# A change to a kernel

A Trainium2 kernel in raw Bass. Each change is traced through the code before it is run; then its result is given, and at the end why.

## The inputs

From the reference program:

~~~python
D_MODEL = 1024
BATCH = 1
SEQ = 256
DEPTH = 2
CTX_LEN = 256
GRID_W = 64
HEAD_DIM = 64
ROPE_THETA = 10000.0
Q_BLOCK = 128
A_HEADS = 8
A_KV_HEADS = 2
W_HEADS = 8
W_KV_HEADS = 2
WINDOW = 128
SSM_HEADS = 16
SSM_HEAD_DIM = 64
SSM_INNER = SSM_HEADS * SSM_HEAD_DIM
SSM_GROUPS = 2
SSM_STATE = 128
SSM_CONV = 3
SSM_CONV_CH = SSM_INNER + 2 * SSM_GROUPS * SSM_STATE
SSM_CHUNK = 128
N_BRANCH = 3
IN_SPLITS = (A_HEADS * HEAD_DIM, A_KV_HEADS * HEAD_DIM, A_KV_HEADS * HEAD_DIM,
             W_HEADS * HEAD_DIM, W_KV_HEADS * HEAD_DIM, W_KV_HEADS * HEAD_DIM,
             SSM_INNER, SSM_CONV_CH, 2 * SSM_HEADS, N_BRANCH * D_MODEL)
IN_PROJ_WIDTH = sum(IN_SPLITS)
N_EXPERTS = 64
TOP_K = 8
N_EXPERT_GROUPS = 8
TOPK_GROUPS = 4
D_EXPERT = 256
D_SHARED = 256
ROUTED_SCALE = 2.5
MOE_BLOCK = 128
EPS = 1e-6
kernel_name = 'hybrid_gqa_ssd_swa_moe_dit'
~~~

The reference program's inputs, by name, type and shape:

~~~text
x: float32 [1, 256, 1024]
c: float32 [1, 1024]
ctx: float32 [1, 256, 1024]
c_ctx: float32 [1024]
w_ada: float32 [2, 1024, 6144]
b_ada: float32 [2, 6144]
g_mix_pre: float32 [2, 1024]
g_mix_post: float32 [2, 1024]
g_ffn_pre: float32 [2, 1024]
g_ffn_post: float32 [2, 1024]
w_in: float32 [2, 1024, 7200]
g_q_a: float32 [2, 64]
g_k_a: float32 [2, 64]
sink_w: float32 [2, 8]
ssm_conv_w: float32 [2, 3, 1536]
ssm_conv_b: float32 [2, 1536]
ssm_dt_bias: float32 [2, 2, 16]
ssm_a_log: float32 [2, 2, 16]
ssm_d: float32 [2, 16]
ssm_norm: float32 [2, 1024]
w_br_a: float32 [2, 512, 1024]
w_br_w: float32 [2, 512, 1024]
w_br_s: float32 [2, 1024, 1024]
w_out: float32 [2, 1024, 1024]
w_router: float32 [2, 1024, 64]
b_router: float32 [2, 64]
we_gate: float32 [2, 64, 1024, 256]
we_up: float32 [2, 64, 1024, 256]
we_down: float32 [2, 64, 256, 1024]
ws_gate: float32 [2, 1024, 256]
ws_up: float32 [2, 1024, 256]
ws_down: float32 [2, 256, 1024]
~~~

## The kernel

This version passes the check below. Parts that the changes do not touch are left out, as marked.

~~~python
import numpy as np
from contextlib import ExitStack
import concourse.bass as bass
from concourse import mybir
F32 = mybir.dt.float32
ALU = mybir.AluOpType
ACT = mybir.ActivationFunctionType
AX = mybir.AxisListType
P = 128
D = 1024
KD = D // P
DEPTH = 2
LAT_TILES, CTX_TILES = 2, 2
TILES = LAT_TILES + CTX_TILES
TOK = TILES * P
SEG = LAT_TILES * P
HD = 64
HEADS, KV = 8, 2
GQ = HEADS // KV
SH, SP_, SG, SN = 16, 64, 2, 128
SI = SH * SP_
CONV_T = 12
N_EXP, D_EXP = 64, 256
# ... lines 24 to 27 left out
TOP_K = 8
I32, U32 = mybir.dt.int32, mybir.dt.uint32
BLOCKS = TOK // P
NONE = float(TOK)
ROW = D + 2 * N_EXP
HALF = P // 2
STATIC = 4
SINGLES = (13, 8)
UNITS, UNITS_FROM = 6, 13
PAIRS_FROM, QUARTER_FROM = 35, 61
ALONE_COL, PAIRS_COL, MIXED_COL, TWICE_COL = 18, 27, 40, 42
TWICE = (STATIC, None)
XG_SLOTS, Y_SLOTS, W_SLOTS = 3, (3, 2), 6
ROW_SLOTS = 5
QUAD_FROM = 36
SPREADS = 3
ROUNDS = (P // TOP_K, HALF // TOP_K)
# ... lines 45 to 47 left out
LATE = QUAD_FROM // 2 + (N_EXP - QUAD_FROM) // 4
# ... lines 49 to 51 left out
X0 = 3
NCH = 512
# ... lines 54 to 59 left out
QUADS, QCOLS = 4, 32
DT_COLS = 2 * SH
QUARTERS = 4
FIRST_ON_ACT = ((6, 1), (7, 0), (7, 1))
GATHERED = 16 * (QUARTERS + 1)
X_GATHERED = 32
LOOP_SEMS = ("x_step", "x_gath", "x_scat", "x_weights", "x_staged")
C_ID, C_UT, C_LT, C_NA, C_NB, C_COS, C_SIN, C_TRI8, C_IOTA, C_TOKV, C_KROW, C_KCOL, C_THR, C_EID, C_COL, C_ONE, C_MOD, C_QUARTER, C_END = (
    0, 128, 256, 384, 512, 640, 768, 896, 960, 1025, 1029, 1093, 1094, 1102, 1103, 1107, 1108, 1109, 1110)
def build_steps(l):
    if l == 0:
        def unit(u):
            a = UNITS_FROM + 4 * (u - 1) if u else 0
            return [((a, a + 1), (3, 1), (0, 0), u), ((a + 1, a + 2), (2, 2), (1, 0), UNITS + u), ((a + 3, a + 2), (3, 1), (0, 2), 2 * UNITS + u)]
# ... lines 74 to 78 left out
        order = unit(0)
# ... lines 80 to 85 left out
        order = [pair(0), pair(2)]
# ... lines 87 to 91 left out
    slot, steps = {}, []
    for ranks, cuts, firsts, col in order:
        for r in ranks:
            slot.setdefault(r, SLOT_ORDER[l][len(slot) % len(SLOT_ORDER[l])])
        steps.append((ranks, tuple(slot[r] for r in ranks), cuts, firsts, col))
    assert len(slot) == N_EXP
    return steps
STEPS = tuple(build_steps(l) for l in range(DEPTH))
def moe_steps(l):
    return STEPS[l]
def loaded_in(l, i):
    ranks, slots = STEPS[l][i][:2]
# ... lines 104 to 106 left out
def row_cuts(cuts):
    w = P // QUARTERS
    return [slice(sum(cuts[:j]) * w, sum(cuts[:j + 1]) * w) for j in range(len(cuts))]
# ... lines 110 to 180 left out
def build(nc, a, cst_d, out):
# ... lines 182 to 184 left out
    before = BEFORE
    ctx = ExitStack()
    with ctx:
# ... lines 188 to 208 left out
        def sem(name):
            name = instance(name)[0]
            if name not in sems:
                sems[name] = ctx.enter_context(nc.semaphore(name))
            return sems[name]
        def stage(name, value):
            return sem(name), value + instance(name)[1]
# ... lines 216 to 228 left out
        mT = at("mT", [P, KD, TOK], r_bc)
        cst = at("cst", [P, C_END], region(C_END * 4))
# ... lines 231 to 280 left out
        xg = [at(f"xg{i}", [P, ROW], o) for i, o in enumerate((r_t + D * 4, r_xs + D * 4, r_xs + D * 4 + ROW * 4))]
        ysb = [at(f"ysb{i}", [P, D], o) for i, o in enumerate((r_bc + 2 * D * 4, r_bc + 3 * D * 4, r_xs))]
        spread = at("spread", [P, SPREADS, SEG], r_xs)
        xgT = at("xgT", [P, 2, KD, P], r_bc)
# ... lines 285 to 288 left out
        tsb = at("tsb", [N_EXP, HALF + TOK], r_rt)
# ... lines 290 to 292 left out
        ext = at("ext", [P, TILES, 2 * N_EXP], r_rt + 4864)
        xoh = at("xoh", [N_EXP, BLOCKS, N_EXP], r_rt + 4864)
        gix8 = at("gix8", [P, BLOCKS * N_EXP], r_rt + 5888)
        gi = at("gi", [P, 56], r_rt + 6912, I32)
        gi8 = at("gi8", [P, 56], r_rt + 7136)
        keys_ = at("keys", [N_EXP, N_EXP], r_rt + 7360)
        sstg = at("sstg", [P, W_SLOTS], r_rt + 7616, I32)
        wst = at("wst", [P, W_SLOTS], r_rt + 7648)
# ... lines 301 to 319 left out
        tsbq = at("tsbq", [N_EXP, QUARTERS, QUARTERS, P // QUARTERS], r_mvf)
        giq = at("giq", [P, QUARTERS, 50], r_mvf + KD * N_EXP * 4, I32)
# ... lines 322 to 337 left out
        ps = ctx.enter_context(nc.psum_tensor("ps", [P, 8, NCH], F32))
# ... lines 339 to 345 left out
        UT, LT = cst[:, C_UT:C_UT + P], cst[:, C_LT:C_LT + P]
# ... lines 347 to 377 left out
        def list_column(l, i):
            ranks, _, _, firsts, c = moe_steps(l)[i]
            if firsts[0] == QUARTERS:
                c = N_EXP + ranks[0]
                return gix[:, c:c + 1], gix8[:, c:c + 1]
            return gi[:, c:c + 1], gi8[:, c:c + 1]
# ... lines 384 to 438 left out
        def ring_source(j):
            l, kind, n = jobs[j]
            rows = lambda w, c: w[:, c:c + NCH].rearrange("(k p) n -> p k n", p=P)
# ... lines 442 to 454 left out
        def parts(j):
# ... lines 456 to 466 left out
            def mark(self, ins, s=None):
                s = s if s is not None else self.own
                self.n[s.name] = self.n.get(s.name, 0) + 1
                ins.then_inc(s, 1)
            def run(self, ins, s=None):
                s = s if s is not None else self.own
                self.mark(ins, s)
                self.eng.wait_ge(s, self.n[s.name])
        block = ctx.enter_context(nc.Block())
        @block.sync
        def _(sp):
            def load_ring(j):
                if j >= RING:
                    sp.wait_ge(*last_use(j - RING))
                src = ring_source(j)
# ... lines 482 to 497 left out
            for l in range(DEPTH):
# ... lines 499 to 507 left out
                steps = moe_steps(l)
                user = {}
                for i in range(len(steps)):
                    ranks, slots = [[z[j] for z in loaded_in(l, i)] for j in range(2)]
# ... lines 512 to 539 left out
                sp.wait_ge(*stage(f"mm_down_{l}", len(steps)))
                with sp.Fori(0, extra_groups(l)) as o:
                    with sp.If(o * XG < n):
                        with sp.Fori(0, XG) as k:
                            j = o * XG + k
                            with sp.If(j < n):
                                e = sp.value_load(xl[0:1, bass.ds(j + X_EXPERT, 1)], min_val=0, max_val=N_EXP - 1)
                                sp.wait_ge(sem(f"x_step_{l}"), j * XSTEPS + (X0 - XSTEPS + 9))
                                for i, w in enumerate(expert(l, e)):
                                    load_weight(2, i, w, D if i == 2 else D_EXP, sem(f"x_weights_{l}"))
                                sp.wait_ge(sem(f"x_step_{l}"), j * XSTEPS + (X0 + 9))
                                sp.sem_inc(sem("sync_passed"), 1)
# ... lines 552 to 555 left out
        def _(pool):
            def rows(dst, src):
                pool.dma_start(dst, src).then_inc(param, 16)
            def dispatch(l):
# ... lines 560 to 566 left out
                for i in range(2):
                    pool.wait_ge(*stage(f"h_written{i}_{l}", 16 * nt // 2))
                pool.wait_ge(*stage(f"mm_wT_{l}", 1))
                for i in range(XG_SLOTS):
                    nc.gpsimd.memset(xg[i][:, :], 0.0).then_inc(sem(f"rows_zeroed_{l}"), 1)
                pool.wait_ge(*stage(f"ev_ext_{l}", 1))
                pool.dma_start((hs_d if l else he_d).rearrange("(t p) n -> p t n", p=P), ext[:, 0:nt, 0:N_EXP if l else 2 * N_EXP]).then_inc(sem(f"ext_written_{l}"), 16)
                pool.wait_ge(*stage(f"ext_written_{l}", 16))
                pool.wait_ge(*stage(f"rows_zeroed_{l}", XG_SLOTS))
                pool.wait_ge(*stage(f"indices_{l}", 1))
                steps = moe_steps(l)
                def gather(i):
                    if i >= XG_SLOTS:
                        pool.wait_ge(*rows_turned(l, i - XG_SLOTS))
                        pool.wait_ge(*stage(f"staged_{l}", i - XG_SLOTS + 1))
                    if l == 0 and i:
                        pool.wait_ge(*stage("indices_0", 2 if i < 3 else 3))
                    if steps[i][3][0] == QUARTERS or l and len(steps[i][0]) == 1:
                        pool.wait_ge(*stage(f"all_indices_{l}", 1))
                    pool.sem_inc(sem("pool_passed"), 1)
                    c = steps[i][4]
                    for t in range(QUARTERS):
                        pool.indirect_dma_start(out=xg[i % XG_SLOTS][:, t * (D // QUARTERS):(t + 1) * (D // QUARTERS)], out_offset=None,
                                                in_=hq_d.rearrange("t (q n) -> (t q) n", q=QUARTERS),
                                                in_offset=bass.IndirectOffsetOnAxis(ap=giq[:, t, c:c + 1], axis=0),
                                                bounds_check=QUARTERS * nt * P - 1, oob_is_err=False).then_inc(sem(f"gath{i % XG_SLOTS}_{l}"), 16)
                    pool.indirect_dma_start(out=xg[i % XG_SLOTS][:, D:D + N_EXP if l else ROW], out_offset=None, in_=hs_d if l else he_d,
                                            in_offset=bass.IndirectOffsetOnAxis(ap=list_column(l, i)[0], axis=0),
                                            bounds_check=nt * P - 1, oob_is_err=False).then_inc(sem(f"gath{i % XG_SLOTS}_{l}"), 16)
                def scatter(i):
# ... lines 597 to 599 left out
                    pool.sem_inc(sem("pool_passed"), 1)
                    pool.indirect_dma_start(out=y_d, out_offset=bass.IndirectOffsetOnAxis(ap=sstg[:, w:w + 1], axis=0),
                                            in_=ysb[i % Y_SLOTS[0]][:, :], in_offset=None,
                                            bounds_check=nt * P * TOP_K - 1, oob_is_err=False).then_inc(sem(f"scat{i % Y_SLOTS[0]}_{l}"), 16)
                ahead = XG_SLOTS + 1
# ... lines 605 to 611 left out
                pool.wait_ge(*stage(f"mm_down_{l}", len(steps)))
# ... lines 613 to 670 left out
            def mod_store(m):
                rows_ = slice(0 if m else 32, 48)
# ... lines 673 to 675 left out
            def mod_load(m, part):
                if part == 0:
                    pool.wait_ge(sem("mod_written"), 16 * sets_with(m))
                lo, hi = (0, 4 * D) if part == 0 else (4 * D, 6 * D)
# ... lines 680 to 724 left out
        def _(pe):
            def mms(o, pairs, start=True, stop=True):
                for i, (lt, rh) in enumerate(pairs):
                    last = nc.tensor.matmul(o, lt, rh, start=start and i == 0, stop=stop and i == len(pairs) - 1)
                return last
            def transposes(bank, ins):
                for i, blk in enumerate(ins):
                    last = nc.tensor.transpose(ps[:, bank, i * P:(i + 1) * P], blk, ident)
# ... lines 733 to 737 left out
            for l in range(DEPTH):
                nt = out_tiles[l]
                def mod_chunk(m, n):
                    w, ready = chunk(m // 2, f"ada{m % 2}", n)
                    pe.wait_ge(*ready)
                    bank = 7 - n % 2 if m == 0 else 7
# ... lines 744 to 746 left out
                    for k in range(KD):
                        j = k % QUADS
                        last = nc.tensor.matmul(ps[j * QCOLS:j * QCOLS + 2, bank, :], cT[:, k::8], w[:, k, :], start=k < QUADS, stop=k >= KD - QUADS)
# ... lines 750 to 768 left out
                def norm_tile(half, t, l=l):
                    kind = f"norm{half}"
                    pe.wait_ge(*stage(f"hn_{kind}_{l}", t + 1))
                    for b in range(2):
# ... lines 773 to 775 left out
                        cols = [slice(4 * b + i, D, KD) if half else slice((4 * b + i) * P, (4 * b + i + 1) * P) for i in range(4)]
# ... lines 777 to 793 left out
                def conv_transposes(ct):
# ... lines 795 to 797 left out
                    src = cu[:, ct % 2, :] if ct < 8 else bcc[:, ct - 8, :]
# ... lines 799 to 953 left out
                def outputs(u):
                    t, g = u // SG, u % SG
                    pe.wait_ge(*stage(f"masked_{l}", u + 1))
                    for p in range(4):
                        for i in range(2):
                            for h in (2 * p, 2 * p + 1):
                                c = (g * 8 + h) * HD
                                rows_, w = ((xs[:, t, c:c + HD], pup), (xdb[:, u % 2, h * HD:(h + 1) * HD], pex))[i]
                                m = nc.tensor.matmul(ps[h % 2 * HD:(h % 2 + 1) * HD, 5, p * P:(p + 1) * P], rows_, w[u % 2][:, h, :], start=i == 0, stop=i == 1)
                    m.then_inc(sem(f"mm_y_{l}"), 1)
                def turned_back(u):
                    last = nt * SG - 1
# ... lines 966 to 989 left out
                for bn in range(6):
# ... lines 991 to 999 left out
                    src = [(oT, 0, 4), (oT, 4, 4), (ysT, 0, 8)][b]
# ... lines 1001 to 1032 left out
                ahead = 1 if nt > 2 else 0
# ... lines 1034 to 1066 left out
                mms(ps[e64, 0, 320:321], [(rtr[:, 8, t, :], cst[:, C_ONE:C_ONE + 1]) for t in range(nt)]).then_inc(sem(f"mm_counts_{l}"), 1)
# ... lines 1068 to 1074 left out
                mms(ps[0:1, 0, 384:448], [(cst[e64, C_EID:C_EID + 1], perm[:, :])])
                mms(ps[e64, 0, 448:449], [(perm[:, :], stat[e64, 1, 0:1])])
                mms(ps[e64, 0, 449:450], [(perm[:, :], cst[e64, C_EID:C_EID + 1])]).then_inc(sem(f"mm_order_{l}"), 1)
                pe.wait_ge(*stage(f"ev_wT_{l}", 1))
                if l == 0:
                    pe.wait_ge(*stage(f"chosen_{l}", 1))
                for t in range(nt):
                    m = mms(ps[:, 3, t * P:t * P + N_EXP], [(wtt[:, t * P:(t + 1) * P], perm[:, :])])
                    if l == 0:
                        m = mms(ps[:, 3, t * P + N_EXP:(t + 1) * P], [(mkt[:, t * P:(t + 1) * P], cumr[:, :])])
# ... lines 1085 to 1102 stand in the diff
                        m = transposes(b, [xg[slot][:, 4 * b + c:D:KD] for c in range(4)])
                    return m
                def gate_up(par, tiles_, bank=2, ks=range(KD)):
                    for k in ks:
                        for s, rows in tiles_:
                            m = nc.tensor.matmul(ps[rows, bank, :].rearrange("p (a n) -> p a n", a=2), xgT[:, par, k, rows],
# ... lines 1109 to 1119 left out
                def do_gu(i):
                    pe.wait_ge(*stage(f"ev_xv_{l}", i + 1))
# ... lines 1122 to 1133 left out
                def do_down(i):
                    pe.wait_ge(*stage(f"ev_hT_{l}", i + 1))
                    if i:
                        pe.wait_ge(*stage(f"ev_ya_{l}", i))
                        pe.wait_ge(*stage(f"ev_yv_{l}", i))
                    for s in steps[i][1]:
                        pe.wait_ge(*stage(f"down_loaded{s}_{l}", 16 * loads_until(l, s, i)))
                    down(i % 2, tiles_of(i)).then_inc(sem(f"mm_down_{l}"), 1)
# ... lines 1142 to 1150 left out
                def list_products(i, early):
                    if i == 3 - early:
                        pe.wait_ge(*stage(f"flags_{l}", 1))
                        bank = list_bank(l, 6)
# ... lines 1155 to 1162 left out
                    if i == LIST_STEP[l]:
                        pe.wait_ge(*stage(f"all_listed_{l}", 1))
                        bank = list_bank(l, 7)
                        for b in range(nt):
                            nc.tensor.transpose(ps[:, bank, b * N_EXP:(b + 1) * N_EXP], tsb[:, HALF + b * P:HALF + (b + 1) * P], i64)
                        quarter_places(bank, nt).then_inc(sem(f"mm_all_lists_{l}"), 1)
# ... lines 1169 to 1177 left out
                def rows_weighted(i):
                    pe.wait_ge(*stage(f"staged_{l}", i + 1))
# ... lines 1180 to 1186 left out
                if l == 0:
                    first_products(0)
                    last_products(0)
                for i in range(len(steps)):
                    if l == 0:
# ... lines 1192 to 1200 stand in the diff
                        if last:
                            first_sums(i - 1)
                            last_sum(i - 1)
                        do_gu(i)
                        if i and not last:
# ... lines 1206 to 1208 left out
                        if i and not last:
# ... lines 1210 to 1216 left out
                with pe.Fori(0, extra_groups(l)) as o:
                    with pe.If(o * XG < n):
                        with pe.Fori(0, XG) as k:
                            i = o * XG + k
                            with pe.If(i < n):
                                xstep = sem(f"x_step_{l}")
                                pe.wait_ge(sem(f"x_gath_{l}"), i * X_GATHERED + X_GATHERED)
                                pe.wait_ge(xstep, i * XSTEPS + (X0 + 1))
                                x_transposes(0).then_inc(xstep, 1)
                                pe.wait_ge(xstep, i * XSTEPS + (X0 + 3))
                                pe.wait_ge(sem(f"x_weights_{l}"), i * 48 + 48)
                                gate_up(0, [(2, slice(0, P))]).then_inc(xstep, 1)
                                pe.wait_ge(xstep, i * XSTEPS + (X0 + 6))
                                transposes(3, [hsg[:, 0, c::2] for c in range(2)]).then_inc(xstep, 1)
                                pe.wait_ge(xstep, i * XSTEPS + (X0 + 8))
                                down(0, [(2, slice(0, P))]).then_inc(xstep, 1)
                                if l:
                                    pe.wait_ge(xstep, i * XSTEPS + (X0 + 10))
# ... lines 1235 to 1237 left out
                for t in range(0 if l else nt):
                    if t:
                        pe.wait_ge(*stage(f"combined_{l}", 3 * t))
                    for j in range(2):
                        rows_, landed = row_piece(l, t, 2 * j)
# ... lines 1243 to 1254 left out
        def _(act):
# ... lines 1256 to 1262 left out
            for l in range(DEPTH):
                nt = out_tiles[l]
                def end():
                    act.wait_ge(do.own, do.n.get(do.own.name, 0))
                    act.sem_inc(phase, 1)
# ... lines 1268 to 1289 left out
                def norm_turned(half, t, l=l):
                    for b in range(2):
                        u = 2 * t + b
                        act.wait_ge(*stage(f"mm_norm{half}_{l}", u + 1))
                        if half == 0 and l:
                            s = 0 if t < LAT_TILES else 1
                            for i in range(4):
                                k = 4 * b + i
                                ins = nc_a.activation(hT[:, k, t * P:(t + 1) * P], ps[:, u % 2, i * P:(i + 1) * P], ACT.Identity,
# ... lines 1299 to 1306 left out
                def post_tile(name, t, src, junk_):
                    if name == "post":
                        act.wait_ge(*(stage(f"mm_sum_{l}", len(moe_steps(l))) if l else stage(f"combined_{l}", 3 * (t + 1))))
                    rows_ = routed_sum(t) if l and name == "post" else src[:, t, :]
# ... lines 1311 to 1354 left out
                def evac_qT(t):
                    nonlocal e
                    for ty in range(2):
                        for part in range(2):
# ... lines 1359 to 1363 left out
                            if part == 0:
                                ins = nc_a.activation(qT[:, ty, :, t * P:(t + 1) * P], ps[:, e % 4, :].rearrange("p (h n) -> p h n", n=P), ACT.Copy)
                            else:
                                ins = nc_a.activation(kT[:, ty, t * P:(t + 1) * P], ps[:, e % 4, 0:P], ACT.Copy)
# ... lines 1368 to 1427 left out
                def backward_sources(u):
                    t, g = u // SG, u % SG
                    for h in range(8):
                        ins = nc_a.activation(mvb[:, h, :], LT, ACT.Copy, scale=dts[:, 1, 1, t, g * 8 + h:g * 8 + h + 1])
# ... lines 1432 to 1578 left out
        def _(dve):
            do = Steps(dve, sem("dve_order"))
# ... lines 1581 to 1583 left out
            for l in range(DEPTH):
                nt = out_tiles[l]
                def end():
                    dve.sem_inc(phase, 1)
# ... lines 1588 to 1801 left out
                for s, d, t in scan_steps(l):
# ... lines 1803 to 1810 left out
                    if s < 3:
                        dve.wait_ge(*stage(f"mm_state_{l}", ns + 1))
                        bank = 2 + 2 * (ns % 2)
# ... lines 1814 to 1864 left out
                for t in range(nt):
                    for g in range(SG):
                        yy = y[:, t, g * NCH:(g + 1) * NCH]
                        ins = v.tensor_scalar(yy, yy, stat[:, 2, 2 * t + g:2 * t + g + 1], None, ALU.mult)
# ... lines 1869 to 1936 left out
                do.run(v.tensor_tensor(R(9), R(8), cst[:, C_TOKV:C_TOKV + nt].unsqueeze(2).to_broadcast([P, nt, N_EXP]), ALU.mult), sem(f"masks_{l}"))
# ... lines 1938 to 1940 left out
                do.run(v.scalar_tensor_tensor(R(10), R(10), ROUTED_SCALE, G(41, 42).to_broadcast([P, nt, N_EXP]), ALU.mult, ALU.mult), sem(f"shares_{l}"))
# ... lines 1942 to 1957 left out
                else:
                    do.mark(ranks_known)
                    do.run(v.tensor_scalar(cumr[:, :], cst[e64, C_IOTA:C_IOTA + N_EXP], rank, None, ALU.is_gt), sem(f"ranked_{l}"))
# ... lines 1961 to 1965 left out
                do.run(v.tensor_copy(xl[0:1, ORDER:ORDER + N_EXP], ps[0:1, 0, 384:448]), sem(f"order_ready_{l}"))
                do.run(v.tensor_copy(sorted2, ps[e64, 0, 448:450]))
                do.run(v.tensor_tensor(stat[e64, 0, 0:BLOCKS], stat[e64, 1, 3:4].to_broadcast([N_EXP, BLOCKS]),
                                       cst[e64, C_THR + l * BLOCKS:C_THR + (l + 1) * BLOCKS], ALU.is_gt), sem(f"flags_{l}"))
                def list_round(r, s=None):
# ... lines 1971 to 1990 stand in the diff
                place_rows = row_cuts((1,) * QUARTERS)
                def form(quarters, rows_, last=None):
                    for qs, cols, blocks, ranks in quarters:
                        to, src = giq[:, qs, cols], by_quarter[:, blocks, ranks]
                        do.mark(to_rows(to, src))
                    for n, (q, cols, block_, ranks) in enumerate(rows_):
                        rows = place_rows[q]
                        ins = v.tensor_scalar(gi[rows, cols], by_quarter[rows, block_, ranks], -1.0, NONE, ALU.mult, ALU.add)
                        do.mark(ins, sem(f"indices_{l}") if n == len(rows_) - 1 and last else None)
                q4, ab, cd, abc, one_, by4 = slice(0, 4), slice(0, 2), slice(2, 4), slice(0, 3), slice(3, 4), 4
                if l == 0:
                    def unit(j, cols, lo, hi, last):
                        rk = lambda k: slice(lo + k, hi, by4)
                        if j == 0:
                            form([(abc, cols, abc, rk(0)), (one_, cols, slice(0, 1), rk(1))], [(q, cols, q, rk(0)) for q in range(3)] + [(3, cols, 0, rk(1))], last)
                        elif j == 1:
                            form([(ab, cols, slice(1, 3), rk(1)), (cd, cols, ab, rk(2))],
                                 [(0, cols, 1, rk(1)), (1, cols, 2, rk(1)), (2, cols, 0, rk(2)), (3, cols, 1, rk(2))], last)
                        else:
# ... lines 2010 to 2015 stand in the diff
                    form([(q4, cols, q4, rk)], [(q, cols, q, rk) for q in range(QUARTERS)])
                    cols, even, odd = slice(PAIRS_COL, MIXED_COL), slice(PAIRS_FROM, QUARTER_FROM, 2), slice(PAIRS_FROM + 1, QUARTER_FROM, 2)
                    form([(ab, cols, ab, even), (cd, cols, ab, odd)], [(q, cols, q % 2, odd if q // 2 else even) for q in range(QUARTERS)])
                    cols, a_, b_ = slice(MIXED_COL, MIXED_COL + 1), slice(PAIRS_FROM - 2, PAIRS_FROM - 1), slice(QUARTER_FROM, QUARTER_FROM + 1)
                    form([(abc, cols, abc, a_), (one_, cols, slice(0, 1), b_)], [(q, cols, q, a_) for q in range(3)] + [(3, cols, 0, b_)])
                    cols, a_, b_, c_ = slice(MIXED_COL + 1, MIXED_COL + 2), *(slice(r, r + 1) for r in (PAIRS_FROM - 1, QUARTER_FROM + 1, QUARTER_FROM + 2))
                    form([(ab, cols, ab, a_), (slice(2, 3), cols, slice(0, 1), b_), (one_, cols, slice(0, 1), c_)],
                         [(0, cols, 0, a_), (1, cols, 1, a_), (2, cols, 0, b_), (3, cols, 0, c_)], True)
                else:
                    cols, even, odd = slice(0, QUAD_FROM // 2), slice(0, QUAD_FROM, 2), slice(1, QUAD_FROM, 2)
                    form([(ab, cols, ab, even), (cd, cols, ab, odd)], [(q, cols, q % 2, odd if q // 2 else even) for q in range(QUARTERS)])
                    cols = slice(QUAD_FROM // 2, LATE)
                    do.mark(to_rows(giq[:, :, cols], by_quarter[:, 0, QUAD_FROM:N_EXP].rearrange("p (s t) -> p t s", t=QUARTERS)))
                    form([], [(q, cols, 0, slice(QUAD_FROM + q, N_EXP, QUARTERS)) for q in range(QUARTERS)], True)
                scale_ = 1 if l else TOP_K
                dve.wait_ge(do.own, do.n[do.own.name])
                dve.wait_ge(*stage(f"indices_{l}", 1 if l else 3))
                known = slice(0, LATE if l else TWICE_COL)
                do.mark(v.tensor_scalar(gi8[:, known], gi[:, known], float(scale_), None, ALU.mult))
# ... lines 2035 to 2056 stand in the diff
                        dve.wait_ge(*stage(f"mm_sum_{l}", i + 1 - SPREADS))
                    (_, token), src = list_column(l, i), xg[i % XG_SLOTS]
                    for r, rows in zip(steps[i][0], row_cuts(steps[i][2])):
                        ins = v.tensor_scalar(spread[rows, i % SPREADS, :], tokens[rows, :], token[rows, :], src[rows, D + r:D + r + 1], ALU.is_equal, ALU.mult)
                    ins.then_inc(sem(f"staged_{l}"), 1)
                def ev_y(i):
# ... lines 2063 to 2068 left out
                    dve.wait_ge(*stage(f"staged_{l}", i + 1))
# ... lines 2070 to 2072 left out
                    v.tensor_scalar(ysb[i % Y_SLOTS[0]][:, NCH:], ps[:, 5, :], wst[:, w:w + 1], None, ALU.mult).then_inc(sem(f"ev_yv_{l}"), 1)
                def list_work(i):
# ... lines 2075 to 2088 left out
                    if i == LIST_STEP[l] + 1 - l:
                        dve.wait_ge(*stage(f"mm_all_lists_{l}", 1))
                        cols, bank = slice(0, nt * N_EXP), list_bank(l, 7)
                        do.run(v.tensor_scalar(gix[:, cols], ps[:, bank, cols], -1.0, NONE, ALU.mult, ALU.add))
                        do.run(v.tensor_scalar(gix8[:, cols], ps[:, bank, cols], -float(scale_), NONE * scale_, ALU.mult, ALU.add))
                        by_quarter = ps[:, bank, nt * N_EXP:(nt + QUARTERS) * N_EXP].rearrange("p (t n) -> p t n", n=N_EXP)
                        if l == 0:
                            do.run(to_rows(giq[:, :, TWICE_COL:TWICE_COL + 1], by_quarter[:, :, TWICE[0]:TWICE[0] + 1]))
                        else:
                            first, stop = STATIC, SINGLES[1]
                            late = slice(LATE, LATE + stop - first)
                            do.run(to_rows(giq[:, :, late], by_quarter[:, :, first:stop]))
                            do.run(v.tensor_scalar(gi[:, late], ps[:, bank, first:stop], -1.0, NONE, ALU.mult, ALU.add))
                            do.run(v.tensor_scalar(gi8[:, late], ps[:, bank, first:stop], -1.0, NONE, ALU.mult, ALU.add))
                        taken = (N_EXP, QUAD_FROM) if l else (N_EXP, QUARTER_FROM, PAIRS_FROM - 1)
# ... lines 2104 to 2114 stand in the diff
                    dve.wait_ge(*stage(f"silu_{l}", i + 1))
                    v.tensor_tensor(hsg[:, i % 2, :], hsg[:, i % 2, :], ps[:, gate_up_bank(l, i), D_EXP:2 * D_EXP], ALU.mult).then_inc(sem(f"hidden_{l}"), 1)
                    if l:
                        list_work(i)
                        if i == 0:
                            turn_rows(1)
                    if i + 2 < len(steps):
                        turn_rows(i + 2)
                        if l == 0:
                            stage_rows(i + 2)
                    if l and i + 1 < len(steps):
                        spread_rows(i + 1)
                    ev_y(i)
                    for r in range(ROUNDS[l] + 2 * i, min(ROUNDS[l] + 2 * i + 2, ROUNDS[0] * nt)):
                        list_round(r)
                        if r == ROUNDS[0] * nt - 1:
                            do.run(list_quarters(0 if l else P), sem(f"all_listed_{l}"))
                    if l == 0:
                        list_work(i)
                if l:
                    dve.wait_ge(*stage(f"mm_sum_{l}", len(steps) - 1))
# ... lines 2136 to 2138 left out
                with dve.Fori(0, extra_groups(l)) as o:
                    with dve.If(o * XG < n):
                        with dve.Fori(0, XG) as k:
                            i = o * XG + k
                            with dve.If(i < n):
                                xstep = sem(f"x_step_{l}")
                                col = dve.value_load(xl[0:1, bass.ds(i + X_COL, 1)], min_val=0, max_val=BLOCKS * N_EXP - 1)
                                rank_ = dve.value_load(xl[0:1, bass.ds(i + X_RANK, 1)], min_val=0, max_val=N_EXP - 1)
                                dve.wait_ge(xstep, i * XSTEPS + X0)
# ... lines 2148 to 2160 left out
                                dve.wait_ge(xstep, i * XSTEPS + (X0 + 5))
                                v.tensor_tensor(hsg[:, 0, :], hsg[:, 0, :], ps[:, 2, D_EXP:2 * D_EXP], ALU.mult).then_inc(xstep, 1)
                def add_rows(t, j):
                    rows_, landed = row_piece(l, t, 2 * j + 1)
                    dve.wait_ge(*landed)
                    for i in range(2):
                        ins = v.tensor_tensor(acc[:, t, :], acc[:, t, :], rows_[:, i, :], ALU.add)
                        do.run(ins, sem(f"combined_{l}") if i == 1 else None)
# ... lines 2169 to 2186 left out
                        norm_rows(0, t, l + 1)
                    if l == 0 and t + 1 < nt:
                        add_sums(t + 1)
                end()
                if l + 1 < DEPTH:
                    end()
SHARED = {"small_products": (("mm_ccol", (1, 1)), ("mm_dt", (2, 2)), ("mm_cum", (1, 1))),
          "x_updated": (("xup_out", (TILES, LAT_TILES)), ("xup_post", (TILES, LAT_TILES))),
          "rows_transposed": (("mm_gn", (2 * TILES, 2 * LAT_TILES)), ("mm_mg", (2 * TILES, 2 * LAT_TILES))),
          "route_products": tuple((f"mm_{n}", (1, 1)) for n in ("router", "mT", "counts", "wT", "v", "order", "ext", "lists", "places", "xlist", "all_lists")),
          "route_steps": tuple((n, (1, 1)) for n in ("masks", "shares", "ranked")) + (("chosen", (1, 0)),) + tuple((n, (1, 1)) for n in ("order_ready", "flags", "listed")) + (("indices", (3, 1)),),
          "extra_steps": tuple((n, (1, 1)) for n in ("places", "list_ready", "all_indices")),
          "route_copies": tuple((n, (1, 1)) for n in ("scores", "ev_mT", "ev_wT", "ev_v", "ev_ext")),
          "decay_steps": tuple((n, (1, 1)) for n in ("stacked", "nabs", "onep", "a_ready", "cum", "scan_done")),
          "decay_functions": tuple((n, (1, 1)) for n in ("dt_parts", "expA", "softexp", "softln", "decays")),
          "squares_summed": (("sq_gn", (2 * TILES, 2 * LAT_TILES)), ("sq_out", (TILES, LAT_TILES)), ("sq_post", (TILES, LAT_TILES))),
          "rstd_found": tuple((f"rstd_{n}", (1, 1) if n == "gn" else (TILES, TILES if n == "qk" else LAT_TILES)) for n in ("qk", "gn", "out", "post")),
          "inv_found": tuple((f"inv_{n}", (1, 1) if n == "gn" else (TILES, TILES if n == "qk" else LAT_TILES)) for n in ("qk", "gn", "out", "post"))}
BEFORE = {'x_loaded': 32,
# ... lines 2206 to 2208 left out
 'rows_zeroed': XG_SLOTS,
# ... lines 2210 to 2225 left out
 'mm_e': 8,
 'mvf': 8,
 'mvb': 8,
 'mm_y': 16,
 'rows_transposed': 16,
 'mm_gate': 24,
 'mm_br': 24,
 'mm_out': 8,
 'route_products': 11,
 'route_copies': 5,
 'extra_steps': 3,
 'mm_sgu': 4,
 'mm_shT': 4,
 'mm_sdown': 4,
 'sq_norm': 8,
 'rstd_norm': 8,
 'ev_norm': 16,
# ... lines 2243 to 2315 left out
~~~

## The check

Each version is built for the chip and then run in the instruction-level simulator with its race detector on. The run must end, and the outputs must be finite and agree with the reference within bounds. A version can fail by a data race, a semaphore race, a deadlock, NaN or inf, wrong values, a read of memory that it has not written, or a refusal by the build. The simulator fills memory that was never written with NaN and refuses most reads of bytes that still belong to an earlier tile. The race detector takes semaphore waits and drains, with what follows from them, as order. Queue order serves between TensorE's matmuls and transposes, except in the row-tile case below; on another engine it does not order a compute instruction's write after an earlier compute instruction's read, whatever the distance. It also counts as data races, when nothing orders them, two engines on one PSUM bank and 32-partition quadrant, reads included; two matmuls from different row tiles of one tiling mode into one bank and quadrant; and two Pool instructions in which different Q7 cores both read or both write the same 16 partitions, the cores being counted from each operand's start partition. A wait on an engine's compute instruction covers its earlier compute instructions. Most reads of SBUF or PSUM bytes last written under another tensor's name are refused, padding included.

## Change 1, to the kernel above

~~~diff
--- before.py
+++ after.py
@@ -1085,18 +1085,21 @@
                 m.then_inc(sem(f"mm_ext_{l}"), 1)
                 for t in range(nt // 2, nt):
                     shared_gate_up(t)
-                ahead = nt - 1 if l == 0 else 0
+                ahead = nt // 2 if l == 0 else 0
                 for t in range(ahead):
                     shared_down(t)
                 pe.wait_ge(*stage(f"listed_{l}", 1))
                 pe.wait_ge(*stage(f"ev_ext_{l}", 1))
-                def quarter_places(bank, c, parts=QUARTERS):
-                    for t in range(parts):
+                def quarter_places(bank, c, parts=range(QUARTERS)):
+                    for t in parts:
                         m = nc.tensor.transpose(ps[:, bank, (c + t) * N_EXP:(c + t + 1) * N_EXP], tsbq[:, t].rearrange("e q n -> e (q n)"), i64)
                     return m
-                quarter_places(3, 2, 2 if l else QUARTERS).then_inc(sem(f"mm_lists_{l}"), 1)
+                quarter_places(3, 2, range(2 if l else QUARTERS - 1)).then_inc(sem(f"mm_lists_{l}"), 1)
                 for t in range(ahead, nt):
                     shared_down(t)
+                if l == 0:
+                    pe.wait_ge(*stage("listed_0", 2))
+                    quarter_places(3, 2, range(QUARTERS - 1, QUARTERS)).then_inc(sem("mm_lists_0"), 1)
                 steps = moe_steps(l)
                 def x_transposes(slot):
                     for b in range(2):
@@ -1192,9 +1195,9 @@
                         if i + 1 < len(steps):
                             first_products(i + 1)
                         do_hT(i)
-                        do_down(i)
                         if i + 1 < len(steps):
                             last_products(i + 1)
+                        do_down(i)
                         list_products(i, 1)
                     else:
                         last = i == len(steps) - 1
@@ -1971,20 +1974,40 @@
                     top, rows = tsb[:, HALF + r * TOP_K:HALF + (r + 1) * TOP_K], vrank[:, 0:nt * P]
                     do.run(v.max(top, rows))
                     do.run(v.match_replace(rows, top, rows, 0.0), s)
-                def list_quarters(place_, parts=QUARTERS):
-                    w = P // QUARTERS
-                    return v.tensor_copy(tsbq[:, 0:parts, :, :], tsb[:, HALF + place_:HALF + place_ + parts * w].rearrange("e (t n) -> e t n", n=w)
-                                         .unsqueeze(2).to_broadcast([N_EXP, parts, QUARTERS, w]))
+                def list_quarters(place_, first=0, stop=QUARTERS):
+                    w, parts = P // QUARTERS, stop - first
+                    return v.tensor_copy(tsbq[:, first:stop, :, :], tsb[:, HALF + place_ + first * w:HALF + place_ + stop * w]
+                                         .rearrange("e (t n) -> e t n", n=w).unsqueeze(2).to_broadcast([N_EXP, parts, QUARTERS, w]))
                 do.run(v.memset(tsb[:, 0:HALF], 0.0))
                 dve.wait_ge(*stage(f"ev_v_{l}", 1))
-                for r in range(ROUNDS[l]):
+                begun = ROUNDS[1] if l else 3 * ROUNDS[0] // 4
+                for r in range(begun):
                     list_round(r)
-                    if r == ROUNDS[l] - 1:
-                        do.run(list_quarters(0, 2 if l else QUARTERS), sem(f"listed_{l}"))
+                    if r == begun - 1:
+                        do.run(list_quarters(0, 0, 2 if l else QUARTERS - 1), sem(f"listed_{l}"))
                     if l == 0 and r % 4 == 3 and nt // 2 + r // 4 < nt:
                         shared_hidden(nt // 2 + r // 4)
                 if l:
                     shared_hidden(1)
+                else:
+                    for r in range(begun, begun + 2):
+                        list_round(r)
+                steps = moe_steps(l)
+                def turn_rows(i):
+                    dve.wait_ge(*stage(f"gath{i % XG_SLOTS}_{l}", GATHERED * (i // XG_SLOTS + 1)))
+                    if i == 0:
+                        dve.wait_ge(*stage(f"mm_shT_{l}", nt))
+                    turned = xg[i % XG_SLOTS][:, 0:D].rearrange("p (t n k) -> p k t n", t=QUARTERS, k=KD)
+                    for k in range(KD):
+                        ins = v.transpose(out=xgT[:, i % 2, k, :], in_=turned[:, k])
+                    ins.then_inc(sem(f"ev_xv_{l}"), 1)
+                def stage_rows(i):
+                    dve.wait_ge(*stage(f"gath{i % XG_SLOTS}_{l}", GATHERED * (i // XG_SLOTS + 1)))
+                    (_, eights), w, src = list_column(l, i), i % W_SLOTS, xg[i % XG_SLOTS]
+                    for r, rows in zip(steps[i][0], row_cuts(steps[i][2])):
+                        v.tensor_copy(wst[rows, w:w + 1], src[rows, D + r:D + r + 1])
+                        ins = v.tensor_tensor(sstg[rows, w:w + 1], src[rows, D + N_EXP + r:D + N_EXP + r + 1], eights[rows, :], ALU.add)
+                    ins.then_inc(sem(f"staged_{l}"), 1)
                 dve.wait_ge(*stage(f"mm_lists_{l}", 1))
                 by_quarter = ps[:, 3, 2 * N_EXP:6 * N_EXP].rearrange("p (t n) -> p t n", n=N_EXP)
                 to_rows = lambda to, src: v.tensor_scalar(to, src, -float(QUARTERS), cst[:, C_QUARTER:C_QUARTER + 1], ALU.mult, ALU.add)
@@ -2010,6 +2033,16 @@
                             form([(abc, cols, abc, rk(3)), (one_, cols, slice(2, 3), rk(2))], [(q, cols, q, rk(3)) for q in range(3)] + [(3, cols, 2, rk(2))], last)
                     for j in range(3):
                         unit(j, slice(j * UNITS, j * UNITS + 1), 0, STATIC, j != 1)
+                    at_once = slice(0, 2 * UNITS + 1, UNITS)
+                    dve.wait_ge(do.own, do.n[do.own.name])
+                    dve.wait_ge(*stage("indices_0", 2))
+                    do.run(v.tensor_scalar(gi8[:, at_once], gi[:, at_once], float(TOP_K), None, ALU.mult))
+                    for r in range(begun + 2, ROUNDS[0]):
+                        list_round(r)
+                    do.run(list_quarters(0, QUARTERS - 1), sem("listed_0"))
+                    turn_rows(0)
+                    stage_rows(0)
+                    dve.wait_ge(*stage("mm_lists_0", 2))
                     for j in range(3):
                         unit(j, slice(j * UNITS + 1, (j + 1) * UNITS), UNITS_FROM, UNITS_FROM + 4 * (UNITS - 1), False)
                     cols, rk = slice(ALONE_COL, PAIRS_COL), slice(STATIC, UNITS_FROM)
@@ -2035,22 +2068,6 @@
                 dve.wait_ge(do.own, do.n[do.own.name])
                 dve.sem_inc(sem(f"x_step_{l}"), X0)
                 end()
-                steps = moe_steps(l)
-                def turn_rows(i):
-                    dve.wait_ge(*stage(f"gath{i % XG_SLOTS}_{l}", GATHERED * (i // XG_SLOTS + 1)))
-                    if i == 0:
-                        dve.wait_ge(*stage(f"mm_shT_{l}", nt))
-                    turned = xg[i % XG_SLOTS][:, 0:D].rearrange("p (t n k) -> p k t n", t=QUARTERS, k=KD)
-                    for k in range(KD):
-                        ins = v.transpose(out=xgT[:, i % 2, k, :], in_=turned[:, k])
-                    ins.then_inc(sem(f"ev_xv_{l}"), 1)
-                def stage_rows(i):
-                    dve.wait_ge(*stage(f"gath{i % XG_SLOTS}_{l}", GATHERED * (i // XG_SLOTS + 1)))
-                    (_, eights), w, src = list_column(l, i), i % W_SLOTS, xg[i % XG_SLOTS]
-                    for r, rows in zip(steps[i][0], row_cuts(steps[i][2])):
-                        v.tensor_copy(wst[rows, w:w + 1], src[rows, D + r:D + r + 1])
-                        ins = v.tensor_tensor(sstg[rows, w:w + 1], src[rows, D + N_EXP + r:D + N_EXP + r + 1], eights[rows, :], ALU.add)
-                    ins.then_inc(sem(f"staged_{l}"), 1)
                 def spread_rows(i):
                     dve.wait_ge(*stage(f"gath{i % XG_SLOTS}_{l}", GATHERED * (i // XG_SLOTS + 1)))
                     if i >= SPREADS:
@@ -2104,11 +2121,11 @@
                         for q, ranks in enumerate(taken):
                             do.run(v.memset(gix[place_rows[q], 0:ranks], int(NONE)))
                             do.run(v.memset(gix8[place_rows[q], 0:ranks], NONE * scale_), sem(f"all_indices_{l}") if q == len(taken) - 1 else None)
-                turn_rows(0)
                 if l:
+                    turn_rows(0)
                     dve.wait_ge(param, params_at(l, 1))
-                (spread_rows if l else stage_rows)(0)
-                if l == 0:
+                    spread_rows(0)
+                else:
                     turn_rows(1)
                     stage_rows(1)
                 for i in range(len(steps)):
~~~

### Trace

1. The diff in order.
 - PE, layer 0: `ahead` goes from 3 to 2. `quarter_places` takes a range. The first call covers parts 0..2 of `tsbq` into `ps` bank 3 and increments `mm_lists_0`. A second block waits `stage("listed_0", 2)`, transposes part 3 and increments `mm_lists_0` again.
 - PE loop, layer 0: `last_products(i + 1)` now comes before `do_down(i)`.
 - DVE: `list_quarters(place_, first, stop)`. `begun` is 12 for layer 0, with two more rounds after it. `turn_rows` and `stage_rows` are defined earlier.
 - DVE after the three first `unit` calls: `gi8` at columns 0, 6, 12; rounds 14 and 15; `list_quarters(0, QUARTERS - 1)` with an increment of `listed_0`; `turn_rows(0)`; `stage_rows(0)`; a wait on `mm_lists_0` 2.
 - The old definitions and the old calls for step 0 in layer 0 are removed.
 - No hunk touches `SHARED` or `BEFORE`.

2. Shapes of the new copy. Part 3: `first=3, stop=4, parts=1, w=32`. The source is `tsb[:, 64+96 : 64+128]`, 32 columns, broadcast to [64,1,4,32]; the target is `tsbq[:, 3:4]`. The first call has parts 0..2 and source columns 64..159, that is 96 list places, and 12 rounds times 8 gives 96. The default call `list_quarters(0 if l else P)` gives first 0, stop 4, as before. For layer 1 the call is `(0, 0, 2)`. These shapes fit.

3. Bank 3 columns. `quarter_places(3, 2, range(3, 4))` writes columns (2+3)*64 = 320..383. `by_quarter` spans 128..383, so part 3 is index 3. Does DVE read bank 3 while PE writes part 3? DVE's unit calls j=0..2 read parts up to 2 (`abc`, `slice(1, 3)`). They come after `mm_lists_0` 1, while PE writes part 3 only after its `listed_0` 2 wait. Safety rests on that wait standing for the second `listed_0` increment, which DVE issues after those units.

4. What number is `stage("listed_0", 2)`? `stage` returns `sem(name), value + instance(name)[1]`, so shared names carry an offset. The body of `instance` is left out. The table reads `"route_steps": tuple((n, (1, 1)) for n in ("masks", "shares", "ranked")) + (("chosen", (1, 0)),) + ... ("order_ready", "flags", "listed")) + (("indices", (3, 1)),)`. The pairs are increments per layer, and `'route_products': 11` equals the eleven names of its row at one each, which confirms that reading. Layer 0 offsets: masks 0, shares 1, ranked 2, chosen 3, order_ready 4, flags 5, listed 6, indices 7. Thus `listed_0` 1 means 7, `listed_0` 2 means 8, and `indices_0` 1, 2, 3 mean 8, 9, 10.

5. Counting DVE's increments. Masks through flags bring 6. The copy after round 11 brings 7. DVE then runs rounds 12 and 13, waits `mm_lists_0` 1, and calls `unit(j, ..., j != 1)` for j = 0, 1, 2. Unit 0 ends with `last` true, and its final row instruction marks `indices_0`: value 8. Unit 2 makes 9. Only then come the `gi8` product, rounds 14 and 15, and the copy into `tsbq[:, 3:4]`, which makes 10.

6. Does PE's new wait therefore cover the copy? It asks for 8, and unit 0 delivers 8. PE may go on to transpose `tsbq[:, 3]` while DVE has two rounds and the copy still to run. Does another wait close it? Between the first `quarter_places` and the second stand only `shared_down(2)` and `shared_down(3)`; their inner waits are left out. `shared_hidden(2)` and `shared_hidden(3)` are issued at r=3 and r=7, before `listed_0` 1, so nothing in their inputs depends on round 15. DVE's later wait on `mm_lists_0` 2 orders the other direction. The PE read and the DVE write of `tsbq[:, 3]` have no order.

7. The same early release reopens step 3. With value 8 reached at unit 0, PE writes bank 3 columns 320..383 while units 1 and 2 read bank 3 on DVE in the same quadrants. The Trainium skill's PSUM page says that two engines on one bank and quadrant collide even at disjoint columns. That is a second unordered pair.

8. Pool. For i ≥ 3, `gather` waits `stage("indices_0", 2 if i < 3 else 3)`, value 10. The second `listed_0` increment now supplies 10. The columns for step 3 are formed afterwards. Gather 3 also waits `rows_turned(0, 0)`, whose body is left out, and `staged_0` 1, which `stage_rows(0)` now posts before those columns are formed. Value 10 no longer covers `giq`. Gathers 0..2 want 8 and 9, which units 0 and 2 give, so those columns are written.

9. `route_products`, incremented by PE. Layer 0 offset of `mm_lists` is 7: first call 8, second 9. DVE's `mm_lists_0` 2 wants 9, met only by the second call. But `mm_places_0` 1 also means 9, so its wait is met before the places products, and xlist and all_lists shift by one likewise. The line `dve.wait_ge(*stage(f"mm_all_lists_{l}", 1))` wants 11, which the xlist increment now reaches. Layer 1 counts start at 11 while PE has made 12.

10. A hang? Every shared counter has more increments than planned, never fewer. `gather(0)` needs `indices_0` 1, posted before `turn_rows(0)` waits on `gath0_0`. Its `mm_shT_0` wait of 4 rests on `shared_gate_up` and `shared_hidden` work that precedes the list copy. No cycle appears.

11. `stage_rows(0)` reads `gi8` column 0. `at_once = slice(0, 13, 6)` gives 0, 6, 12, and `do.run` waits after the write. DVE waits for `indices_0` 2 (9) before reading `gi`, and 9 is unit 2's increment. This is sound.

12. PE order swap: `last_products(i+1)` before `do_down(i)`. Their bodies, and the banks they use, are partly left out; nothing decides here.

13. Kind of failure. All increments on `route_steps` come from DVE in order, so 8 is always the same increment; the wait simply names the wrong one. The earliest unordered pairs are PE against DVE on `tsbq[:, 3]` and on bank 3. If PE arrives before the copy, it may meet bytes at `r_mvf` last held under another name; that depends on timing, while the lack of order holds on every schedule. The forecast is a data race, with the stale read second.

Verdict before the run: it fails with a data race (chance of passing: 5 in 100).

### Result

The version failed with a data race.

~~~text
RaceCondition: Single-core race (core 0)
READ(tsbq_146) without proper synchronization with prior op WRITE(tsbq_146) which is DVE instruction #669, but this READ is only synchronized with DVE instructions through #651.
Prior Instruction I-15335 : DVE TensorCopy wait:S[dve_order]>=359 out=[dt.float32@tsbq_146_set+384:[[512, 64], [1, 128]]] in=[dt.float32@tsb_118_set+160:[[576, 64], [32, 1], [0, 4], [1, 32]]]  update:S[route_steps]++1
Current Instruction I-6836 :  PE Matmult wait:S[route_steps]>=8 out=[dt.float32@ps_set+1856:[[4096, 128], [1, 64]]] in=[dt.float32@cst_58_set:[[1110, 64], [1, 64]], dt.float32@tsbq_146_set+384:[[512, 64], [1, 128]]] start_tensor_calc=True stop_tensor_calc=True is_transpose=True tile_size=(64, 128) tile_position=(0, 0)  update:S[route_products]++1
~~~

## Trying a fix

Steps 4-6 found it: the DVE copy #669 feeds part 3 (`tsbq`+384), while PE's `route_steps`>=8 is met by #651, likely unit 0's mark. PE needs a signal after the copy; `ev_xv_0` adds no increment. Step 9's `mm_lists` count needs the tables.

~~~diff
--- before.py
+++ after.py
@@ -1099,5 +1099,5 @@
                     shared_down(t)
                 if l == 0:
-                    pe.wait_ge(*stage("listed_0", 2))
+                    pe.wait_ge(*stage("ev_xv_0", 1))
                     quarter_places(3, 2, range(QUARTERS - 1, QUARTERS)).then_inc(sem("mm_lists_0"), 1)
                 steps = moe_steps(l)
@@ -2040,5 +2040,5 @@
                     for r in range(begun + 2, ROUNDS[0]):
                         list_round(r)
-                    do.run(list_quarters(0, QUARTERS - 1), sem("listed_0"))
+                    do.run(list_quarters(0, QUARTERS - 1))
                     turn_rows(0)
                     stage_rows(0)
@@ -2211,5 +2211,5 @@
           "x_updated": (("xup_out", (TILES, LAT_TILES)), ("xup_post", (TILES, LAT_TILES))),
           "rows_transposed": (("mm_gn", (2 * TILES, 2 * LAT_TILES)), ("mm_mg", (2 * TILES, 2 * LAT_TILES))),
-          "route_products": tuple((f"mm_{n}", (1, 1)) for n in ("router", "mT", "counts", "wT", "v", "order", "ext", "lists", "places", "xlist", "all_lists")),
+          "route_products": tuple((f"mm_{n}", (2 if n == "lists" else 1, 1)) for n in ("router", "mT", "counts", "wT", "v", "order", "ext", "lists", "places", "xlist", "all_lists")),
           "route_steps": tuple((n, (1, 1)) for n in ("masks", "shares", "ranked")) + (("chosen", (1, 0)),) + tuple((n, (1, 1)) for n in ("order_ready", "flags", "listed")) + (("indices", (3, 1)),),
           "extra_steps": tuple((n, (1, 1)) for n in ("places", "list_ready", "all_indices")),
@@ -2249,5 +2249,5 @@
  'mm_br': 24,
  'mm_out': 8,
- 'route_products': 11,
+ 'route_products': 12,
  'route_copies': 5,
  'extra_steps': 3,
~~~

`turn_rows(0)` posts `ev_xv_0` after the copy and the three units, so PE's read and its bank 3 write are both ordered. `route_steps` returns to ten, restoring gather 3's wait; `route_products` becomes twelve in both tables. `turn_rows(0)` needs only gather 0 and the four shared transposes, likely all ahead of PE's wait. The left-out product bodies, swapped around `do_down`, and their banks remain the main risk. Chance of passing: 77 in 100.

The patched version passed the check.

The run confirms that the PE wait, the dropped `listed_0` increment and the two table edits suffice together; no hunk was tested alone, and the patched version was not run on a chip. The patch cures the fault but adds more order than needed: PE's transpose of part 3 now also waits for gather 0 and all of `turn_rows(0)`, giving up its overlap with them. The remark on the four shared transposes rests partly on left-out lines.

## Why change 1 failed

The rule: `stage` returns an absolute value on a shared counter, so a wait is sure to name the right instruction only while increments are issued in the order and number that `SHARED` gives. Before the change they were: one `listed`, then three `indices`. The change put a second `listed` between the second and third `indices`, so PE's wait for 8 was met by the first `indices`.

From `unit(0)`'s last row, DVE still has `unit(1)` and `unit(2)` (six instructions each), the `gi8` product, two rounds (four) and the copy: 651+6+6+1+4+1 = 669.

A chip could be harmed too: engines are ordered only by semaphores, so PE could transpose old bytes, and its bank 3 write could meet DVE's reads, which the Trainium skill's PSUM page calls a collision (not run).

The trace in hindsight. The trace's forecast of a data race was right, and steps 4 to 6 decided it. Step 10's "Every shared counter has more increments than planned" is too wide, since only `route_steps` and `route_products` gain one, but no counter falls short, so its finding of no hang stands. The bank 3 pair of step 7, the early `indices_0` release of step 8 and the `mm_places_0` and `mm_all_lists_0` shifts of step 9 follow from the code but are not in the message; the patched version has none of them. Steps 4, 6, 8, 9, 10 and 12 met left-out lines; the first result settles the one in step 4 about `instance`, and that nothing left out before the second `quarter_places` closes step 6. Step 12's swap stands unchanged in the patched version, which passed. Step 13's stale name at `r_mvf` was a guess.

To carry over. When a change adds, removes or moves an increment under a name that shares a counter by a fixed table, recompute each absolute wait value from the table and list the increments in issue order, to see which instruction really meets it.
